# Ordering of the compression track and the two key-stacking tracks that share one scratch slot

A Trainium2 kernel in Tile, reviewed for correctness before it was run.

## The reference

~~~python
import jax, jax.numpy as jnp
from jax import lax
import numpy as np
D_MODEL = 2048
BATCH = 1
SEQ = 256
DEPTH = 1
PLE_DIM = 256
EPS = 1e-6
NEG = -1e30
FORCE = 1e3
MAX_POS_OFFSET = 1024
M_WIDTH = D_MODEL // 2
M_HEADS = 4
M_HEAD_DIM = M_WIDTH // M_HEADS
M_CONV = 4
M_CHUNK = 64
N_WIDTH = D_MODEL - M_WIDTH
N_HEAD_DIM = 64
N_HEADS = N_WIDTH // N_HEAD_DIM
N_KV = 4
CMP_BLOCK = 32
CMP_STRIDE = 16
CMP_HIDDEN = 128
SEL_BLOCK = 64
N_SELECT = 16
WINDOW = 512
NSA_Q_BLOCK = 64
ROPE_THETA = 500000.0
ROT_DIM = N_HEAD_DIM // 4
D_MIX = M_WIDTH + N_WIDTH
KV_W = N_KV * N_HEAD_DIM
IN_SPLITS = (M_WIDTH,) * 5 + (M_HEADS, M_HEADS) + (N_WIDTH,) + (KV_W,) * 6 + (3 * N_HEADS, N_WIDTH)
D_IN = sum(IN_SPLITS)
kernel_name = "hybrid_mlstm_nsa_parallel_heads"
def rmsnorm(x, g):
    xf = x.astype(jnp.float32)
    y = xf * lax.rsqrt(jnp.mean(xf * xf, axis=-1, keepdims=True) + EPS)
    return (y * g.astype(jnp.float32)).astype(x.dtype)
def split_cols(h, sizes):
    cuts = [int(c) for c in np.cumsum(sizes)[:-1]]
    return jnp.split(h, cuts, axis=-1)
def heads(a, n):
    return a.reshape(a.shape[0], a.shape[1], n, -1)
def partial_rope(x, positions):
    half = ROT_DIM // 2
    inv = ROPE_THETA ** (-(jnp.arange(half, dtype=jnp.float32) * 2.0 / ROT_DIM))
    ang = positions.astype(jnp.float32)[..., None] * inv
    cos = jnp.cos(ang)[:, :, None, :]
    sin = jnp.sin(ang)[:, :, None, :]
    xr = x[..., :ROT_DIM].astype(jnp.float32)
    x1, x2 = xr[..., :half], xr[..., half:]
    rot = jnp.concatenate([x1 * cos - x2 * sin, x2 * cos + x1 * sin], axis=-1).astype(x.dtype)
    return jnp.concatenate([rot, x[..., ROT_DIM:]], axis=-1)
def causal_conv(a, w, b):
    S = a.shape[1]
    ap = jnp.pad(a, ((0, 0), (M_CONV - 1, 0), (0, 0)))
    y = b + w[M_CONV - 1] * a
    for j in range(M_CONV - 1):
        y = y + w[j] * ap[:, j:j + S]
    return y
def head_layernorm(h, g):
    mu = jnp.mean(h, axis=-1, keepdims=True)
    var = jnp.mean(jnp.square(h - mu), axis=-1, keepdims=True)
    y = (h - mu) * lax.rsqrt(var + EPS)
    return y.reshape(h.shape[0], h.shape[1], -1) * g.astype(jnp.float32)
def mlstm_chunk_step(carry, xs):
    C, n, m = carry
    q, k, v, ig, lf = xs
    L = q.shape[2]
    b = jnp.cumsum(lf, axis=-1)
    causal = jnp.tril(jnp.ones((L, L), dtype=bool))
    D = jnp.where(causal, b[..., :, None] - b[..., None, :] + ig[..., None, :], NEG)
    m_inter = b + m[..., None]
    m_t = jnp.maximum(m_inter, jnp.max(D, axis=-1))
    A = jnp.exp(D - m_t[..., None]) * jnp.einsum('bhtd,bhsd->bhts', q, k)
    inter = jnp.exp(m_inter - m_t)
    num = jnp.einsum('bhts,bhsd->bhtd', A, v) + inter[..., None] * jnp.einsum('bhtk,bhvk->bhtv', q, C)
    den = jnp.sum(A, axis=-1) + inter * jnp.einsum('bhtk,bhk->bht', q, n)
    h = num / jnp.maximum(jnp.abs(den), 1.0)[..., None]
    bL = b[..., -1]
    w_end = bL[..., None] - b + ig
    m_new = jnp.maximum(bL + m, jnp.max(w_end, axis=-1))
    w_s = jnp.exp(w_end - m_new[..., None])
    decay = jnp.exp(bL + m - m_new)
    C = decay[..., None, None] * C + jnp.einsum('bhs,bhsv,bhsk->bhvk', w_s, v, k)
    n = decay[..., None] * n + jnp.einsum('bhs,bhsk->bhk', w_s, k)
    return (C, n, m_new), h
def mlstm_mixer(q, k, v, ig, lf):
    B, S, H, dh = q.shape
    L = M_CHUNK
    NC = S // L
    def chunks(a):
        return a.reshape(B, NC, L, H, dh).transpose(1, 0, 3, 2, 4)
    def gchunks(a):
        return a.reshape(B, NC, L, H).transpose(1, 0, 3, 2)
    init = (jnp.zeros((B, H, dh, dh), jnp.float32), jnp.zeros((B, H, dh), jnp.float32),
            jnp.zeros((B, H), jnp.float32))
    _, hs = lax.scan(mlstm_chunk_step, init, (chunks(q), chunks(k), chunks(v), gchunks(ig), gchunks(lf)))
    return hs.transpose(1, 0, 3, 2, 4).reshape(B, S, H, dh)
def compress(a, pos, w1, w2):
    B, S, G, dh = a.shape
    R = CMP_BLOCK // CMP_STRIDE
    n16 = S // CMP_STRIDE
    nc = n16 - R + 1
    a16 = a.reshape(B, n16, CMP_STRIDE, G, dh)
    blocks = jnp.concatenate([a16[:, r:r + nc] for r in range(R)], axis=2)
    blocks = blocks + pos[None, None, :, None, :]
    flat = blocks.transpose(0, 1, 3, 2, 4).reshape(B, nc, G, CMP_BLOCK * dh)
    return jax.nn.gelu(flat @ w1) @ w2
def sel_overlap(nc, nsel):
    tok = np.arange(nc)[:, None] * CMP_STRIDE + np.arange(CMP_BLOCK)[None, :]
    onehot = (tok[..., None] // SEL_BLOCK) == np.arange(nsel)
    return jnp.asarray(onehot.mean(axis=1).astype(np.float32))
def nsa_mixer(q, kc, vc, ks, vs, kw, vw, gates, pos_k, pos_v, ck_w1, ck_w2, cv_w1, cv_w2):
    B, S, H, dh = q.shape
    G = kc.shape[2]
    J = H // G
    QB = NSA_Q_BLOCK
    NB = S // QB
    kcmp = compress(kc, pos_k, ck_w1, ck_w2)
    vcmp = compress(vc, pos_v, cv_w1, cv_w2)
    nc = kcmp.shape[1]
    c_end = jnp.arange(nc) * CMP_STRIDE + CMP_BLOCK - 1
    nsel = S // SEL_BLOCK
    n_top = min(N_SELECT, nsel)
    overlap = sel_overlap(nc, nsel)
    ksb = ks.reshape(B, nsel, SEL_BLOCK, G, dh).transpose(0, 3, 1, 2, 4)
    vsb = vs.reshape(B, nsel, SEL_BLOCK, G, dh).transpose(0, 3, 1, 2, 4)
    kw_pad = jnp.pad(kw, ((0, 0), (WINDOW, 0), (0, 0), (0, 0)))
    vw_pad = jnp.pad(vw, ((0, 0), (WINDOW, 0), (0, 0), (0, 0)))
    bi = jnp.arange(B)[:, None, None, None]
    gi = jnp.arange(G)[None, :, None, None]
    blk = jnp.arange(nsel)
    def block_fn(args):
        c, qc, gc = args
        t = c * QB + jnp.arange(QB)
        qg = qc.reshape(B, QB, G, J, dh).transpose(0, 2, 3, 1, 4)
        mask_c = c_end[None, :] <= t[:, None]
        s = jnp.einsum('bgjqd,bcgd->bgjqc', qg, kcmp).astype(jnp.float32)
        p_c = jax.nn.softmax(jnp.where(mask_c, s, NEG), axis=-1) * mask_c
        o_cmp = jnp.einsum('bgjqc,bcgd->bgjqd', p_c.astype(vcmp.dtype), vcmp)
        imp = jnp.einsum('bgjqc,cn->bgqn', p_c, overlap)
        cur = (t // SEL_BLOCK)[:, None]
        valid = blk[None, :] * SEL_BLOCK <= t[:, None]
        forced = (blk[None, :] == 0) | (blk[None, :] == cur) | (blk[None, :] == cur - 1)
        score = jnp.where(valid, imp + jnp.where(forced, FORCE, 0.0), NEG)
        _, idx = lax.top_k(score, n_top)
        kg = ksb[bi, gi, idx]
        vg = vsb[bi, gi, idx]
        kpos = idx[..., None] * SEL_BLOCK + jnp.arange(SEL_BLOCK)
        mask_s = (kpos <= t[:, None, None])[:, :, None]
        s = jnp.einsum('bgjqd,bgqnld->bgjqnl', qg, kg).astype(jnp.float32)
        s = jnp.where(mask_s, s, NEG).reshape(B, G, J, QB, n_top * SEL_BLOCK)
        p_s = jax.nn.softmax(s, axis=-1).reshape(B, G, J, QB, n_top, SEL_BLOCK)
        o_sel = jnp.einsum('bgjqnl,bgqnld->bgjqd', p_s.astype(vg.dtype), vg)
        kwc = lax.dynamic_slice_in_dim(kw_pad, c * QB, QB + WINDOW, axis=1)
        vwc = lax.dynamic_slice_in_dim(vw_pad, c * QB, QB + WINDOW, axis=1)
        kp = c * QB - WINDOW + jnp.arange(QB + WINDOW)
        mask_w = (kp[None, :] <= t[:, None]) & (kp[None, :] > t[:, None] - WINDOW) & (kp[None, :] >= 0)
        s = jnp.einsum('bgjqd,bkgd->bgjqk', qg, kwc).astype(jnp.float32)
        p_w = jax.nn.softmax(jnp.where(mask_w, s, NEG), axis=-1)
        o_win = jnp.einsum('bgjqk,bkgd->bgjqd', p_w.astype(vwc.dtype), vwc)
        g = gc.reshape(B, QB, G, J, 3).transpose(0, 2, 3, 1, 4)
        o = g[..., 0:1] * o_cmp + g[..., 1:2] * o_sel + g[..., 2:3] * o_win
        return o.transpose(0, 3, 1, 2, 4).reshape(B, QB, H * dh)
    q_blocks = q.reshape(B, NB, QB, H, dh).swapaxes(0, 1)
    g_blocks = gates.reshape(B, NB, QB, H, 3).swapaxes(0, 1)
    out = lax.map(block_fn, (jnp.arange(NB), q_blocks, g_blocks))
    return out.swapaxes(0, 1).reshape(B, S, H * dh)
def setup_inputs(seed: int = 0) -> dict:
    key = jax.random.key(seed)
    k = jax.random.split(key, 24)
    f32 = jnp.float32
    def nrm(kk, shape, scale):
        return jax.random.normal(kk, shape, f32) * scale
    x = nrm(k[0], (BATCH, SEQ, D_MODEL), 1.0)
    p = nrm(k[1], (DEPTH, BATCH, SEQ, PLE_DIM), 1.0)
    offset = jax.random.randint(k[2], (BATCH, 1), 0, MAX_POS_OFFSET, dtype=jnp.int32)
    positions = offset + jnp.arange(SEQ, dtype=jnp.int32)[None, :]
    norm_g = 1.0 + nrm(k[3], (DEPTH, D_MODEL), 0.02)
    w_in = nrm(k[4], (DEPTH, D_MODEL, D_IN), D_MODEL ** -0.5)
    conv_w = nrm(k[5], (DEPTH, M_CONV, 2 * M_WIDTH), M_CONV ** -0.5)
    conv_b = nrm(k[6], (DEPTH, 2 * M_WIDTH), 0.01)
    b_igate = nrm(k[7], (DEPTH, M_HEADS), 0.1)
    b_fgate = jnp.linspace(3.0, 6.0, M_HEADS, dtype=f32)[None, :] + nrm(k[8], (DEPTH, M_HEADS), 0.1)
    m_norm_g = 1.0 + nrm(k[9], (DEPTH, M_WIDTH), 0.02)
    cmp_pos_k = nrm(k[10], (DEPTH, CMP_BLOCK, N_HEAD_DIM), 0.02)
    cmp_pos_v = nrm(k[11], (DEPTH, CMP_BLOCK, N_HEAD_DIM), 0.02)
    cmp_k_w1 = nrm(k[12], (DEPTH, CMP_BLOCK * N_HEAD_DIM, CMP_HIDDEN), (CMP_BLOCK * N_HEAD_DIM) ** -0.5)
    cmp_k_w2 = nrm(k[13], (DEPTH, CMP_HIDDEN, N_HEAD_DIM), CMP_HIDDEN ** -0.5)
    cmp_v_w1 = nrm(k[14], (DEPTH, CMP_BLOCK * N_HEAD_DIM, CMP_HIDDEN), (CMP_BLOCK * N_HEAD_DIM) ** -0.5)
    cmp_v_w2 = nrm(k[15], (DEPTH, CMP_HIDDEN, N_HEAD_DIM), CMP_HIDDEN ** -0.5)
    w_out = nrm(k[16], (DEPTH, D_MIX, D_MODEL), D_MIX ** -0.5)
    ple_gate_w = nrm(k[17], (DEPTH, D_MODEL, D_MODEL), D_MODEL ** -0.5)
    ple_proj_w = nrm(k[18], (DEPTH, PLE_DIM, D_MODEL), PLE_DIM ** -0.5)
    ple_norm_g = 1.0 + nrm(k[19], (DEPTH, D_MODEL), 0.02)
    final_norm_g = 1.0 + nrm(k[20], (D_MODEL,), 0.02)
    return {"x": x, "p": p, "positions": positions, "norm_g": norm_g, "w_in": w_in,
            "conv_w": conv_w, "conv_b": conv_b, "b_igate": b_igate, "b_fgate": b_fgate,
            "m_norm_g": m_norm_g, "cmp_pos_k": cmp_pos_k, "cmp_pos_v": cmp_pos_v,
            "cmp_k_w1": cmp_k_w1, "cmp_k_w2": cmp_k_w2, "cmp_v_w1": cmp_v_w1, "cmp_v_w2": cmp_v_w2,
            "w_out": w_out, "ple_gate_w": ple_gate_w, "ple_proj_w": ple_proj_w,
            "ple_norm_g": ple_norm_g, "final_norm_g": final_norm_g}
def reference(x, p, positions, norm_g, w_in, conv_w, conv_b, b_igate, b_fgate, m_norm_g,
              cmp_pos_k, cmp_pos_v, cmp_k_w1, cmp_k_w2, cmp_v_w1, cmp_v_w2, w_out,
              ple_gate_w, ple_proj_w, ple_norm_g, final_norm_g):
    B, S, _ = x.shape
    f32 = jnp.float32
    for l in range(DEPTH):
        h = rmsnorm(x, norm_g[l])
        (mq, mk, mv, mo, mz, mi, mf, nq, kc, vc, ks, vs, kw, vw, ng, nz) = split_cols(h @ w_in[l], IN_SPLITS)
        qk = jax.nn.silu(causal_conv(jnp.concatenate([mq, mk], axis=-1), conv_w[l], conv_b[l]))
        mq_c, mk_c = qk[..., :M_WIDTH], qk[..., M_WIDTH:]
        ig = mi.astype(f32) + b_igate[l].astype(f32)
        lf = jax.nn.log_sigmoid(mf.astype(f32) + b_fgate[l].astype(f32))
        hm = mlstm_mixer(heads(mq_c, M_HEADS).astype(f32),
                         (heads(mk_c, M_HEADS) * (M_HEAD_DIM ** -0.5)).astype(f32),
                         heads(mv, M_HEADS).astype(f32), ig, lf)
        hm = head_layernorm(hm, m_norm_g[l]).astype(x.dtype)
        m_out = hm * jax.nn.sigmoid(mo) * jax.nn.silu(mz)
        q = partial_rope(heads(nq, N_HEADS) * (N_HEAD_DIM ** -0.5), positions)
        n_att = nsa_mixer(q,
                          partial_rope(heads(kc, N_KV), positions), heads(vc, N_KV),
                          partial_rope(heads(ks, N_KV), positions), heads(vs, N_KV),
                          partial_rope(heads(kw, N_KV), positions), heads(vw, N_KV),
                          jax.nn.sigmoid(ng).reshape(B, S, N_HEADS, 3),
                          cmp_pos_k[l], cmp_pos_v[l], cmp_k_w1[l], cmp_k_w2[l], cmp_v_w1[l], cmp_v_w2[l])
        n_out = n_att * jax.nn.silu(nz)
        x = x + jnp.concatenate([m_out, n_out], axis=-1) @ w_out[l]
        ple = rmsnorm(p[l] @ ple_proj_w[l], ple_norm_g[l])
        x = x + jax.nn.sigmoid(x @ ple_gate_w[l]) * ple
    return rmsnorm(x, final_norm_g)
_drawn_inputs = setup_inputs
def setup_inputs(seed=0):
    import zlib
    import numpy as np
    out = dict(_drawn_inputs(seed))
    spreads = {}
    factors = {'norm_g': 7.151,
     'conv_b': 200.0,
     'b_igate': 64.0,
     'm_norm_g': 37.585,
     'cmp_pos_k': 23.418,
     'cmp_pos_v': 58.774,
     'ple_norm_g': 200.0,
     'final_norm_g': 23.799}
    for name, (base, spread) in spreads.items():
        noise = np.random.default_rng([zlib.crc32(name.encode()), seed]).standard_normal(out[name].shape)
        drawn = base * np.exp(spread * noise) if base else spread * noise
        out[name] = __import__('jax').numpy.asarray(drawn.astype(out[name].dtype))
    for name, factor in factors.items():
        out[name] = (out[name] * factor).astype(out[name].dtype)
    return out
~~~

## The kernel before

This version deadlocked:

~~~text
DeadlockException: Deadlock detected!
Tile kst_891 (needed by I-892, InstTensorCopy from kernel.py::310) is waiting for a slot of tag 'hm' of pool 'tmp' (bufs=1); all of that tag's slots are held by movr_888.
Tile wraw_960 (needed by I-961, InstDMACopy from kernel.py::126) is waiting for a slot of tag 'wraw' (without tag= or offset=, a tile's tag is its name) of pool 'wp' (bufs=4); all of that tag's slots are held by wraw_846, wraw_870, wraw_894, wraw_919.
If the tiles on a line above must be live at the same time, raise bufs= for their tag or give some of them another tag.
  line 1178, in kernel: with tile.TileContext(nc) as tc:
~~~

Parts that the change does not touch are left out, as marked.

~~~python
import math
from contextlib import ExitStack
import numpy as np
import concourse.bass as bass
import concourse.tile as tile
from concourse import mybir
from concourse._compat import with_exitstack
from concourse.masks import make_identity
F32 = mybir.dt.float32
F32R = mybir.dt.float32r
I32 = mybir.dt.int32
AF = mybir.ActivationFunctionType
OP = mybir.AluOpType
AX = mybir.AxisListType
D = 2048
S = 256
T = S // 128
KT = D // 128
PLE = 256
EPS = 1e-6
NEG = -1e30
MH, MD = 4, 256
NH, ND, NG, NJ = 16, 64, 4, 4
MW = MH * MD
NW = NH * ND
KVW = NG * ND
CONV = 4
CB, CS, CHID = 32, 16, 128
NC16 = S // CS
ROT = ND // 4
HALF = ROT // 2
THETA = 500000.0
C_MQ, C_MK, C_MV, C_MO, C_MZ = 0, MW, 2 * MW, 3 * MW, 4 * MW
C_MI = 5 * MW
C_NQ = C_MI + 2 * MH
C_KC = C_NQ + NW
C_VC, C_KS, C_VS, C_KW, C_VW = (C_KC + i * KVW for i in range(1, 6))
C_NG = C_KC + 6 * KVW
C_NZ = C_NG + 3 * NH
MAGIC = 12582912.0
def span(c0, n):
    return list(range(c0, c0 + n))
STREAM = [("cs", "w_in", span(C_KC, 512) + span(C_KS, 512), KT, 1)]
# ... lines 44 to 54 left out
N_COLS = 336
# ... lines 56 to 79 left out
def hybrid_block(ctx, tc, x, xT, pT, positions, wst, cols, w1in, ple_norm_g, final_norm_g, out):
    nc = tc.nc
    V, A, G, PE = nc.vector, nc.scalar, nc.gpsimd, nc.tensor
    const = ctx.enter_context(tc.tile_pool(name="const", bufs=1))
    wp = ctx.enter_context(tc.tile_pool(name="wp", bufs=4))
    tmp = ctx.enter_context(tc.tile_pool(name="tmp", bufs=1))
    psum = ctx.enter_context(tc.tile_pool(name="psum", bufs=1, space=bass.MemoryType.PSUM))
    ctx.enter_context(tc.manual_schedule())
    def main_ps(shape):
        return psum.tile(shape, F32, name="mainps", tag="main", bufs=3)
    def aux(shape, dt=F32):
        return psum.tile(shape, dt, name="auxps", tag="aux", bufs=2)
    def wide(shape):
        return psum.tile(shape, F32, name="wideps", tag="wide", bufs=1)
    def t2(shape, dt=F32, name="t2"):
        return tmp.tile(shape, dt, name=name, tag="t2", bufs=5)
    def t4(shape, dt=F32, name="t4"):
        return tmp.tile(shape, dt, name=name, tag="t4", bufs=4)
# ... lines 98 to 113 left out
    class Unit:
# ... lines 115 to 117 left out
        def load(self, n=1):
            b = self.b
            self.raw = wp.tile([128, b.ku, b.W], F32, name="wraw", tag="wraw")
# ... lines 121 to 127 left out
        def prep(self, n=1):
            b = self.b
            self.hi = wp.tile([128, b.ku, b.W], F32R, name="whi", tag="whi")
            self.lo = wp.tile([128, b.ku, b.W], F32R, name="wlo", tag="wlo")
# ... lines 132 to 165 left out
    tracks = []
    done = set()
    def advance():
        for g in list(tracks):
# ... lines 170 to 173 left out
    LOAD, PREP = 4, 2
    WARM = 16
    stream = []
    HD = D // 2
    csb = const.tile([128, N_COLS - 3 * ND], F32, name="csb")
# ... lines 179 to 181 left out
    boot = tmp.tile([128, S + 3 * ND], F32, name="boot", tag="pcT")
# ... lines 183 to 185 left out
    pos_i = const.tile([128, T], I32, name="pos_i")
    xf = tmp.tile([128, KT, S], F32, name="xf", tag="kT")
# ... lines 188 to 190 left out
    ident = const.tile([128, 128], F32, name="ident")
    make_identity(nc, ident)
    mh = const.tile([128, T * MH], F32, name="mh")
    V.memset(mh, -0.5)
    warm = const.tile([128, 1], F32, name="warm")
    A.activation(warm, mh[:, 0:1], AF.Sin)
    identr = const.tile([128, 128], F32R, name="identr")
    V.tensor_copy(identr, ident)
    fold = tmp.tile([128, 64], F32, name="fold", tag="cst")
    V.tensor_tensor(fold, ident[:, 0:64], ident[:, 64:128], OP.add)
    inv = const.tile([128, HALF], F32, name="inv")
# ... lines 202 to 204 left out
    hT = tmp.tile([128, 2, KT, S], F32R, name="hT", tag="hT")
    rr = const.tile([128, T], F32, name="rr")
    rb = const.tile([128, S], F32, name="rb")
    rh = const.tile([128, T], F32, name="rh")
    rq = const.tile([128, T], F32, name="rq")
    ones = const.tile([128, 4], F32, name="ones")
# ... lines 211 to 225 left out
        for t in range(T):
            PE.matmul(ps[:, t], xsq[:, t * 128:(t + 1) * 128], ones, start=True, stop=True)
        yield
        V.tensor_scalar(rr, ps[:, :, 0], 1.0 / D, EPS, op0=OP.mult, op1=OP.add)
        G.tensor_tensor(rr, rr, mh[:, 0:T], OP.pow)
        yield
        V.tensor_scalar(rh, rr, 0.5, None, op0=OP.mult)
        V.tensor_scalar(rq, rr, ND ** -0.5, None, op0=OP.mult)
        ps = aux([128, S])
        for t in range(T):
            PE.matmul(ps[:, t * 128:(t + 1) * 128], rr[:, t:t + 1].to_broadcast([128, 128]), ident,
                      start=True, stop=True)
        yield
        V.tensor_copy(rb, ps)
    def h_of(kt):
        return hT[:, 0, kt], hT[:, 1, kt]
    mask_q = const.tile([128, 128], F32, name="mask_q")
    mask_t = const.tile([128, 128], F32, name="mask_t")
    cadd = const.tile([128, T, NC16], F32, name="cadd")
    cmul = const.tile([128, T, NC16], F32, name="cmul")
    gmask = const.tile([128, NG], F32, name="gmask")
    def masks():
        G.memset(mask_q, 0.0)
        G.affine_select(out=mask_q, in_=mask_q, compare_op=OP.is_ge, fill=NEG, base=0,
                        pattern=[[-1, 128]], channel_multiplier=1)
        G.memset(mask_t, 0.0)
        G.affine_select(out=mask_t, in_=mask_t, compare_op=OP.is_ge, fill=NEG, base=0,
                        pattern=[[1, 128]], channel_multiplier=-1)
        for m, on, off in ((cadd, 0.0, NEG), (cmul, 1.0, 0.0)):
            G.memset(m, on)
            G.affine_select(out=m, in_=m, compare_op=OP.is_ge, fill=off, base=-(CB - 1),
                            pattern=[[128, T], [-CS, NC16]], channel_multiplier=1)
        G.memset(gmask, 1.0)
        for h in range(2):
            m = gmask[h * 64:(h + 1) * 64]
            G.affine_select(out=m, in_=m, compare_op=OP.is_ge, fill=0.0, base=0,
                            pattern=[[-NC16, NG]], channel_multiplier=1)
            G.affine_select(out=m, in_=m, compare_op=OP.is_ge, fill=0.0, base=NC16 - 1,
                            pattern=[[NC16, NG]], channel_multiplier=-1)
    cos16 = const.tile([128, T, 2, HALF], F32, name="cos16")
    nsin = const.tile([128, T, HALF], F32, name="nsin")
    trig = const.tile([128, 2, T, HALF], F32, name="trig")
    sin8 = trig[:, 1]
    def rope_tables():
        posf = const.tile([128, T], F32, name="posf")
        V.tensor_copy(posf, pos_i)
        akk = t2([128, 2, 2, T, HALF], name="akk")
        ang, kk = akk[:, 0], akk[:, 1]
        for t in range(T):
            V.tensor_scalar(ang[:, 0, t], inv, posf[:, t:t + 1], None, op0=OP.mult)
        V.tensor_copy(ang[:, 1], ang[:, 0])
        V.tensor_scalar(kk[:, 0], ang[:, 0], 1.0 / (2 * math.pi), 0.25, op0=OP.mult, op1=OP.add)
        V.tensor_scalar(kk[:, 1], ang[:, 1], 1.0 / (2 * math.pi), None, op0=OP.mult)
        V.tensor_scalar(kk, kk, MAGIC, None, op0=OP.add)
        V.tensor_scalar(kk, kk, MAGIC, None, op0=OP.subtract)
        yield
        a1 = 6.28125
        a2 = float(math.floor((2 * math.pi - a1) * 2 ** 20) / 2 ** 20)
        a3 = float(np.float32(2 * math.pi - a1 - a2))
        for c in (a1, a2, a3):
            V.scalar_tensor_tensor(ang, kk, -c, ang, op0=OP.mult, op1=OP.add)
        V.tensor_scalar(ang[:, 0], ang[:, 0], math.pi / 2, None, op0=OP.add)
        V.tensor_scalar(ang, ang, 3.1415925, -3.1415925, op0=OP.min, op1=OP.max)
        yield
        A.activation(trig, ang, AF.Sin)
        V.tensor_copy(cos16, trig[:, 0][:, :, None, :].to_broadcast([128, T, 2, HALF]))
        V.tensor_scalar(nsin, trig[:, 1], -1.0, None, op0=OP.mult)
    def rope(xv, nh):
        tt = (t4 if nh > NG else t2)([128, 2, T, nh, ROT], name="rope")
        a, b = tt[:, 0], tt[:, 1]
        c = cos16.rearrange("p t a b -> p t (a b)")
        V.tensor_tensor(a, xv[:, :, :, 0:ROT], c[:, :, None, :].to_broadcast([128, T, nh, ROT]), OP.mult)
        V.tensor_tensor(b[:, :, :, 0:HALF], xv[:, :, :, HALF:ROT],
                        nsin[:, :, None, :].to_broadcast([128, T, nh, HALF]), OP.mult)
        V.tensor_tensor(b[:, :, :, HALF:ROT], xv[:, :, :, 0:HALF],
                        sin8[:, :, None, :].to_broadcast([128, T, nh, HALF]), OP.mult)
        V.tensor_tensor(xv[:, :, :, 0:ROT], a, b, OP.add)
    kT = tmp.tile([128, NG, 2, 2, S], F32R, name="kT", tag="kT")
    vst = {}
    def k_stack(kx, b):
        rope(kx.rearrange("p t (g d) -> p t g d", d=ND), NG)
        yield
        kst = tmp.tile([128, T * NG, 2, 2, ND], F32R, name="kst", tag="hm")
        kb = kx.rearrange("p t (g d) -> p (t g) d", d=ND)[:, :, None, :].to_broadcast([128, T * NG, 2, ND])
        A.copy(kst[:, :, 0], kb)
        V.tensor_tensor(kst[:, :, 1], kb, kst[:, :, 0].bitcast(F32), OP.subtract)
        yield
        prev = None
        for g in range(NG + 1):
            if prev is not None:
                A.copy(kT[:, g - 1, :, b], prev)
            if g < NG:
                prev = aux([128, 2, S], F32R)
                for hl in range(2):
                    for t in range(T):
                        PE.transpose(prev[:, hl, t * 128:(t + 1) * 128],
                                     kst[:, t * NG + g, hl].rearrange("p a b -> p (a b)"), identr)
                yield
        done.add(f"k{b}")
    kcmpT = tmp.tile([128, NG, 2, NC16], F32R, name="kcmpT", tag="kcmpT")
    vcm = tmp.tile([128, NG, 2, ND], F32R, name="vcm", tag="vcm")
    w1 = []
    w1r = []
    def cmp_hidden(kx, pcol, w, is_v):
        ps = [aux([128, S]) for _ in range(2)]
        for gp in range(2):
            for t in range(T):
                PE.transpose(ps[gp][:, t * 128:(t + 1) * 128], kx[:, t, gp * 128:(gp + 1) * 128], ident)
        yield
        kcs = t4([128, NG, S], name="kcs")
        for half in range(2):
            for gp in range(2):
                for g2 in range(2):
                    src = ps[gp][g2 * 64:(g2 + 1) * 64, half:S]
                    dst = kcs[half * 64:(half + 1) * 64, 2 * gp + g2, 0:S - half]
                    if gp:
                        A.copy(dst, src)
                    else:
                        V.tensor_copy(dst, src)
        yield
        mov = t4([128, CS, NG, NC16], name="mov")
        G.memset(mov[:, :, :, NC16 - 1:NC16], 0.0)
        kv = kcs.rearrange("p g (c j two) -> p j g c two", two=2, j=8)[:, :, :, :, 0]
        for jh in range(2):
            for g in range(NG):
                G.tensor_tensor(mov[:, jh * 8:(jh + 1) * 8, g, 0:NC16 - 1], kv[:, :, g, jh:jh + NC16 - 1],
                                pcol[:, jh * 8:(jh + 1) * 8, None].to_broadcast([128, 8, NC16 - 1]), OP.add)
        yield
        yield
        yield
        movr = tmp.tile([128, CS, 2, NG, NC16], F32R, name="movr", tag="hm")
        for h in range(2):
            js = slice(h * 8, (h + 1) * 8)
            hi, lo = (movr[:, js, i] for i in range(2))
            A.copy(hi, mov[:, js])
            V.tensor_tensor(lo, mov[:, js], hi.bitcast(F32), OP.subtract)
            yield
        while f"w1{int(is_v)}" not in done:
            yield
        ps = aux([128, 2 * CHID])
        for j in range(CS):
            PE.matmul(ps, movr[:, j].rearrange("p a g c -> p (a g c)"), w[:, j].rearrange("p a h -> p (a h)"),
                      start=j == 0, stop=j == CS - 1)
        yield
        pev = t2([128, 2 * CHID], name="pev")
        A.copy(pev, ps)
        yield
        ps = aux([128, NG * NC16])
        for i in range(2):
            PE.matmul(ps, pev[:, i * CHID:(i + 1) * CHID], fold, start=i == 0, stop=i == 1)
        yield
        a = t2([128, 5, NG * NC16], name="gl")
        hid = a[:, 3:5]
        V.tensor_copy(a[:, 0], ps)
        V.tensor_tensor(a[:, 1], a[:, 0], a[:, 0], OP.mult)
        V.tensor_scalar(a[:, 1], a[:, 1], 0.044715, 1.0, op0=OP.mult, op1=OP.add)
        V.tensor_tensor(a[:, 1], a[:, 1], a[:, 0], OP.mult)
        A.activation(a[:, 2], a[:, 1], AF.Tanh, scale=math.sqrt(2.0 / math.pi))
        yield
        V.scalar_tensor_tensor(a[:, 2], a[:, 2], 1.0, a[:, 0], op0=OP.add, op1=OP.mult)
        V.tensor_scalar(hid, a[:, 2][:, None, :].to_broadcast([128, 2, NG * NC16]), 0.5, None, op0=OP.mult)
        yield
        if not is_v:
            ps = aux([128, NG, NC16])
            PE.matmul(ps.rearrange("p g c -> p (g c)"), w2k.rearrange("p a d -> p (a d)"), hid[:, 0],
                      start=True, stop=True)
            yield
            A.copy(kcmpT[:, :, 0], ps)
            V.tensor_tensor(kcmpT[:, :, 1], ps, kcmpT[:, :, 0].bitcast(F32), OP.subtract)
            return
        ps = aux([128, ND])
        PE.matmul(ps, hid.rearrange("p a c -> p (a c)"), w2v, start=True, stop=True)
        yield
        H = NG * NC16
        G.memset(vcm[H:128, :, 1].bitcast(F32), 0.0)
        for g in range(NG):
            A.activation(vcm[:, g, 0], ps, AF.Copy, scale=gmask[:, g:g + 1])
        for g in range(NG):
            V.scalar_tensor_tensor(vcm[0:H, g, 1], ps[0:H], gmask[0:H, g:g + 1], vcm[0:H, g, 0].bitcast(F32),
                                   op0=OP.mult, op1=OP.subtract)
    def load_w1(i):
        raw = tmp.tile([128, CS, CHID], F32, name="w1raw", tag=("s8", "mv")[i])
        nc.sync.dma_start(raw, w1in[i])
        w1r.append(raw)
        w1.append(tmp.tile([128, CS, 2, CHID], F32R, name="w1", tag=("qT", "qk")[i]))
    def split_w1(raws):
        for i, (ww, raw) in enumerate(zip(w1, raws)):
            for j in range(0, CS, 4):
                js = slice(j, j + 4)
                A.copy(ww[:, js, 0], raw[:, js])
                G.tensor_tensor(ww[:, js, 1], raw[:, js], ww[:, js, 0].bitcast(F32), OP.subtract)
                yield
            done.add(f"w1{i}")
    def compress(kcx, vcx):
        rope(kcx.rearrange("p t (g d) -> p t g d", d=ND), NG)
        yield
        yield
        yield from cmp_hidden(kcx, pkcol, w1[0], False)
        yield
        yield from cmp_hidden(vcx, pvcol, w1[1], True)
        done.add("cmp")
    def ev_c(ps):
        kcx, vcx = t2([128, T, KVW], name="kx"), t2([128, T, KVW], name="kx")
        for t in range(T):
            A.activation(kcx[:, t], ps[t][:, 0:KVW], AF.Copy, scale=rr[:, t:t + 1])
            A.activation(vcx[:, t], ps[t][:, KVW:2 * KVW], AF.Copy, scale=rr[:, t:t + 1])
        tracks.append(compress(kcx, vcx))
    def split_v(ps_v, b):
        vs = tmp.tile([128, T, NG, 2, ND], F32R, name=f"vst{b}", tag=f"vst{b}")
        for t in range(T):
            v = ps_v[t].rearrange("p (g d) -> p g d", d=ND)
            A.activation(vs[:, t, :, 0], v, AF.Copy, scale=rr[:, t:t + 1])
            V.scalar_tensor_tensor(vs[:, t, :, 1], v, rr[:, t:t + 1], vs[:, t, :, 0].bitcast(F32),
                                   op0=OP.mult, op1=OP.subtract)
        vst[b] = vs
    def ev_s(ps):
        kx = t2([128, T, KVW], name="kx")
        for t in range(T):
            A.activation(kx[:, t], ps[t][:, 0:KVW], AF.Copy, scale=rr[:, t:t + 1])
        split_v([a[:, KVW:2 * KVW] for a in ps], 0)
        tracks.append(k_stack(kx, 0))
    def ev_cs(ps):
        ev_s(ps[2:4])
        ev_c(ps[0:2])
    def cs_banks():
        c = wide([128, T, 512])
        return [c[:, 0], c[:, 1], main_ps([128, 512]), main_ps([128, 512])]
    def ev_kw(ps):
        kx = t2([128, T, KVW], name="kx")
        for t in range(T):
            A.activation(kx[:, t], ps[t], AF.Copy, scale=rr[:, t:t + 1])
        def go():
            while "k0" not in done:
                yield
            yield from k_stack(kx, 1)
        tracks.append(go())
    gates = const.tile([128, T, NH, 3], F32, name="gates")
    def ev_vw(ps):
        split_v([a[:, 0:KVW] for a in ps], 1)
        for t in range(T):
            A.activation(gates[:, t].rearrange("p h b -> p (h b)"), ps[t][:, KVW:KVW + 3 * NH], AF.Tanh,
                         scale=rh[:, t:t + 1])
        V.tensor_scalar(gates, gates, 1.0, 0.25, op0=OP.add, op1=OP.mult)
        done.add("vw")
    zif = const.tile([128, T, 2 * MH], F32, name="zif")
    q = None
    def ev_q(i):
        def f(ps):
            nonlocal q
            if i == 0:
                q = tmp.tile([128, T, NW], F32, name="q", tag="q8")
            lo = i * 344 - 2 * MH
            for t in range(T):
                if i == 0:
                    A.activation(zif[:, t], ps[t][:, 0:2 * MH], AF.Copy, scale=rr[:, t:t + 1])
                    A.activation(q[:, t, 0:344 - 2 * MH], ps[t][:, 2 * MH:344], AF.Copy, scale=rq[:, t:t + 1])
                else:
                    A.activation(q[:, t, lo:lo + 344], ps[t], AF.Copy, scale=rq[:, t:t + 1])
            if i == 0:
                tracks.append(mlstm_gates())
            if i == 2:
                tracks.append(nsa())
        return f
    qT = None
    natt = None
    pcT = None
    def nsa():
        nonlocal natt, qT
        while "cmp" not in done:
            yield
        qT = tmp.tile([128, NH, S], F32R, name="qT", tag="qT")
        rope(q.rearrange("p t (h d) -> p t h d", d=ND), NH)
        yield
        HQ = 8
        prev = []
        for h0 in range(0, NH, HQ):
            qst = tmp.tile([128, T, HQ, 2, ND], F32R, name="qst", tag="s8")
            for t in range(T):
                qv = q[:, t, h0 * ND:(h0 + HQ) * ND].rearrange("p (h d) -> p h d", d=ND)
                A.copy(qst[:, t, :, 0], qv)
                V.tensor_tensor(qst[:, t, :, 1], qv, qst[:, t, :, 0].bitcast(F32), OP.subtract)
            yield
            for hh in range(0, HQ, 2):
                for h, ps in prev:
                    A.copy(qT[:, h:h + 2], ps)
                ps = aux([128, 2, S], F32R)
                for a in range(2):
                    for t in range(T):
                        PE.transpose(ps[:, a, t * 128:(t + 1) * 128],
                                     qst[:, t, hh + a].rearrange("p a b -> p (a b)"), identr)
                prev = [(h0 + hh, ps)]
                yield
        for h, ps in prev:
            A.copy(qT[:, h:h + 2], ps)
        natt = tmp.tile([128, NW // 128, S], F32, name="natt", tag="q8")
        psc = wide([128, T, NH, 2, NC16])
        for t in range(T):
            for h in range(NH):
                PE.matmul(psc[:, t, h].rearrange("p a c -> p (a c)"), qT[:, h, t * 128:(t + 1) * 128],
                          kcmpT[:, h // NJ].rearrange("p a c -> p (a c)"), start=True, stop=True)
            yield
        pc = t2([128, T, NJ, NG, NC16], name="pc")
        for t in range(T):
            sc = psc[:, t].rearrange("p (g j) a c -> p g j a c", g=NG)
            pg = pc[:, t].rearrange("p j g c -> p g j c")
            V.tensor_tensor(pg, sc[:, :, :, 0], cadd[:, t, None, None, :].to_broadcast([128, NG, NJ, NC16]), OP.add)
            V.tensor_tensor(pg, sc[:, :, :, 1], pg, OP.add)
        tracks.append(cmp_probs(pc))
        while not {"k0", "k1", "vw"} <= done:
            yield
        yield from attend_all()
    def cmp_probs(pc):
        nonlocal pcT
        pcT = tmp.tile([128, T, NJ, 128], F32R, name="pcT", tag="pcT")
        cst = tmp.tile([128, 2, T, NJ, NG], F32, name="cst", tag="cst")
        a0, a1 = (cst[:, i].rearrange("p t j g -> p (t j g)") for i in range(2))
        pcf = pc.rearrange("p t j g c -> p (t j g) c")
        V.tensor_reduce(a0, pcf, axis=AX.X, op=OP.max)
        G.tensor_tensor(pcf, pcf, a0[:, :, None].to_broadcast([128, T * NH, NC16]), OP.subtract)
        yield
        A.activation(pcf, pcf, AF.Exp)
        V.tensor_reduce(a1, pcf, axis=AX.X, op=OP.add)
        V.reciprocal(a1, a1)
        for t in range(T):
            pt = pc[:, t].rearrange("p j g c -> p (j g) c")
            G.tensor_tensor(pt, pt, cmul[:, t, None, :].to_broadcast([128, NH, NC16]), OP.mult)
        while "vw" not in done:
            yield
        V.tensor_tensor(cst[:, 1].rearrange("p t j g -> p t g j"), cst[:, 1].rearrange("p t j g -> p t g j"),
                        gates[:, :, :, 0].rearrange("p t (g j) -> p t g j", g=NG), OP.mult)
        G.tensor_tensor(pcf, pcf, a1[:, :, None].to_broadcast([128, T * NH, NC16]), OP.mult)
        yield
        yield
        H = NG * NC16
        for t in range(T):
            ps = psum.tile([H, NJ, 128], F32, name="pcps", tag="acc", bufs=1)
            for j in range(NJ):
                PE.transpose(ps[:, j], pc[:, t, j].rearrange("p g c -> p (g c)"), ident)
            yield
            A.copy(pcT[0:H, t], ps)
            V.tensor_tensor(pcT[H:128, t], ps, pcT[0:H, t].bitcast(F32), OP.subtract)
            yield
        done.add("pcT")
    def attend_all():
        subs = [(g, t, j0) for g in range(NG) for t in range(T) for j0 in range(0, NJ, NJ // (t + 1))]
        st8 = {}
        po_of = {}
        def s_qk(k):
            g, t, j0 = subs[k]
            nk, jn = (t + 1) * 128, NJ // (t + 1)
            ps = wide([128, jn, 2, nk])
            for j in range(jn):
                for hl in range(2):
                    PE.matmul(ps[:, j], qT[:, g * NJ + j0 + j, t * 128:nk], kT[:, g, hl, :, 0:nk],
                              start=hl == 0, stop=hl == 1)
            st8[k] = dict(ps=ps)
        def s_max(k):
            g, t, j0 = subs[k]
            nk, jn = (t + 1) * 128, NJ // (t + 1)
            d = st8[k]
            rws = d["ps"].rearrange("p j b k -> p (j b) k")
            dg = rws[:, :, t * 128:nk]
            V.tensor_tensor(dg, dg, mask_q[:, None, :].to_broadcast([128, 2 * jn, 128]), OP.add)
            d["st"] = st = tmp.tile([128, 3, jn, 2], F32, name="st", tag="st", bufs=4)
            V.tensor_reduce(st[:, 0].rearrange("p j b -> p (j b)"), rws, axis=AX.X, op=OP.max, negate=True)
        def s_exp(k, part):
            g, t, j0 = subs[k]
            jn = NJ // (t + 1)
            d = st8[k]
            st = d["st"]
            if not part:
                d["pr"] = t4([128, jn, 2, (t + 1) * 128], name="pr")
            for i in range(part * jn, (part + 1) * jn):
                j, b = divmod(i, 2)
                A.activation(d["pr"][:, j, b], d["ps"][:, j, b], AF.Exp, bias=st[:, 0, j, b:b + 1],
                             accum_out=st[:, 1, j, b:b + 1])
        def s_scale(k):
            g, t, j0 = subs[k]
            nk, jn = (t + 1) * 128, NJ // (t + 1)
            d = st8[k]
            st = d["st"]
            V.reciprocal(st[:, 2], st[:, 1])
            V.tensor_tensor(st[:, 2], st[:, 2], gates[:, t, g * NJ + j0:g * NJ + j0 + jn, 1:3], OP.mult)
            pf = d["pr"].rearrange("p j b k -> p (j b) k")
            G.tensor_tensor(pf, pf, d["st"][:, 2].rearrange("p j b -> p (j b)")[:, :, None].to_broadcast(
                [128, 2 * jn, nk]), OP.mult)
        def s_tr(k):
            g, t, j0 = subs[k]
            jn = NJ // (t + 1)
            d = st8[k]
            d["pt"] = []
            for b in range(2):
                pt = aux([128, t + 1, jn, 128])
                for s in range(t + 1):
                    for j in range(jn):
                        PE.transpose(pt[:, s, j], d["pr"][:, j, b, s * 128:(s + 1) * 128], ident)
                d["pt"].append(pt)
        def s_hl(k):
            g, t, j0 = subs[k]
            jn = NJ // (t + 1)
            d = st8[k]
            d["pT"] = pTs = []
            for b in range(2):
                ptf = d["pt"][b].rearrange("p s j n -> p s (j n)")
                pT = t4([128, 2, t + 1, jn * 128], F32R, name="pT")
                A.copy(pT[:, 0], ptf)
                V.tensor_tensor(pT[:, 1], ptf, pT[:, 0].bitcast(F32), OP.subtract)
                pTs.append(pT)
        def s_pv(k):
            g, t, j0 = subs[k]
            jn = NJ // (t + 1)
            pTs = st8[k]["pT"]
            assert "pcT" in done
            if j0 == 0:
                po_of[g, t] = psum.tile([128, NJ, 128], F32, name="po", tag="acc", bufs=1)
            po = po_of[g, t]
            if j0 == 0:
                PE.matmul(po.rearrange("p j n -> p (j n)"), vcm[:, g].rearrange("p a d -> p (a d)"),
                          pcT[:, t].rearrange("p j n -> p (j n)"), start=True, stop=False, skip_group_check=True)
            o = po[:, j0:j0 + jn].rearrange("p j n -> p (j n)")
            for b in range(2):
                for s in range(t + 1):
                    v = vst[b][:, s, g]
                    last = b == 1 and s == t and j0 + jn == NJ
                    PE.matmul(o, v.rearrange("p a d -> p (a d)"), pTs[b][:, 0, s], start=False, stop=last,
                              skip_group_check=True)
                    PE.matmul(o[0:ND], v[:, 0], pTs[b][:, 1, s], start=False, stop=last, skip_group_check=True)
        def s_fin(k):
# ... lines 654 to 666 left out
        for k in range(n + 2):
# ... lines 668 to 677 left out
            run(s_exp, k, 1)
            while k and "pcT" not in done:
                yield
            run(s_pv, k - 1)
            yield
        done.add("nsa")
    gm3 = const.tile([96, S], F32R, name="gm3")
    pick = const.tile([96, MH], F32R, name="pick")
    gc = const.tile([128, T, MH], F32, name="gc")
    def mlstm_gates():
# ... lines 688 to 690 left out
        lg = const.tile([128, 4, T, MH], F32, name="lg")
# ... lines 692 to 737 left out
        V.tensor_copy(gc, ps)
        done.add("gates")
    qk = None
    def ev_qk(i):
        def f(ps):
            nonlocal qk
            if i == 0:
                qk = tmp.tile([128, 2 * MW // 128, S], F32, name="qk", tag="qk")
# ... lines 746 to 756 left out
    def conv(i, raws):
        for m in range(2):
# ... lines 759 to 771 left out
            V.scalar_tensor_tensor(yy, th, 1.0, yy, op0=OP.add, op1=OP.mult)
        done.add(f"conv{i}")
    mv = None
    def ev_mv(i):
        def f(ps):
            nonlocal mv
            if i == 0:
                mv = tmp.tile([128, T, MH, MD + 1], F32, name="mv", tag="mv")
# ... lines 780 to 787 left out
    def mlstm():
        nonlocal hm
        while not {"nsa", "gates", "conv3"} <= done:
            yield
        hm = tmp.tile([128, T, MH, MD], F32, name="hm", tag="hm")
        bst = tmp.tile([128, T, MH, 6], F32, name="bst", tag="bst")
        mva = tmp.tile([128, T, MH, 2], F32, name="mva", tag="mva")
        den = tmp.tile([128, 3, T, MH], F32, name="den", tag="den")
# ... lines 796 to 856 left out
        for t in range(T):
# ... lines 858 to 860 left out
            yield
        done.add("mlstm")
    gmt = None
    def ev_mo(i):
        def f(ps):
            nonlocal gmt
            if i == 0:
                gmt = tmp.tile([128, T, MW], F32, name="gmt", tag="s8")
# ... lines 869 to 882 left out
    def gate_m(i, tzs):
        nonlocal mixm
        for t in range(T):
            sl = gmt[:, t, i * 512:(i + 1) * 512]
            V.scalar_tensor_tensor(sl, sl, 1.0, tzs[t], op0=OP.add, op1=OP.mult)
            yield
        while "mlstm" not in done:
            yield
        for t in range(T):
# ... lines 892 to 894 left out
        if i == 0:
            mixm = tmp.tile([128, 2, KT // 2, S], F32R, name="mixm", tag="qk")
        hf = hm.rearrange("p t h d -> p t (h d)")
        for k0 in range(4 * i, 4 * i + 4, 2):
            ps = aux([128, 2, S])
            for j in range(2):
                for t in range(T):
                    PE.transpose(ps[:, j, t * 128:(t + 1) * 128], hf[:, t, (k0 + j) * 128:(k0 + j + 1) * 128], ident)
            yield
            for j in range(2):
                hi, lo = mixm[:, 0, k0 + j], mixm[:, 1, k0 + j]
                g = mgcol[:, k0 + j:k0 + j + 1]
                A.activation(hi, ps[:, j], AF.Copy, scale=g)
                V.scalar_tensor_tensor(lo, ps[:, j], g, hi.bitcast(F32), op0=OP.mult, op1=OP.subtract)
        done.add(f"mix{i}")
    def ev_nz(i):
        def f(ps):
            nonlocal mixn
            if i == 0:
                mixn = tmp.tile([128, 2, KT // 2, S], F32R, name="mixn", tag="qT")
# ... lines 915 to 921 left out
    def gate_n(i, tzs):
        for m in range(2):
            k0 = 4 * i + 2 * m
            th = t2([128, 2, S], name="th")
            A.activation(th, tzs[m], AF.Tanh, scale=0.5)
            V.scalar_tensor_tensor(tzs[m], th, 1.0, tzs[m], op0=OP.add, op1=OP.mult)
            G.tensor_tensor(tzs[m], tzs[m], natt[:, k0:k0 + 2], OP.mult)
        yield
        for m in range(2):
            k0 = 4 * i + 2 * m
            A.copy(mixn[:, 0, k0:k0 + 2], tzs[m])
            V.tensor_tensor(mixn[:, 1, k0:k0 + 2], tzs[m], mixn[:, 0, k0:k0 + 2].bitcast(F32), OP.subtract)
        done.add(f"nix{i}")
    def mix_of(kt):
        m, k = (mixm, kt) if kt < KT // 2 else (mixn, kt - KT // 2)
# ... lines 937 to 940 left out
    pss = const.tile([128, T, 4], F32, name="pss")
    prr = const.tile([128, T], F32, name="prr")
    def ple_in():
        nonlocal pTt, ple
        while "nsa" not in done:
            yield
        pin = t2([128, PLE // 128, S], name="pin")
# ... lines 948 to 954 left out
        ple = tmp.tile([128, T, D], F32, name="ple", tag="kT")
# ... lines 956 to 971 left out
    def ple_norm():
        nonlocal pgb
        while "x2" not in done:
            yield
        pgb = tmp.tile([128, D], F32, name="pgb", tag="s8")
# ... lines 977 to 984 left out
        for t in range(T):
            for i in range(4):
# ... lines 987 to 989 left out
                yield
        done.add("ple")
    x2 = []
    fgb = None
    x2T = None
    def load_x2():
        nonlocal fgb, x2T
        while not {"mix0", "mix1", "nix0", "nix1"} <= done:
            yield
        x2T = tmp.tile([128, 2, KT, S], F32R, name="x2T", tag="hT")
        for t in range(T):
            xx = tmp.tile([128, D], F32, name="x2", tag=("hm", "q8")[t])
            x2.append(xx)
        for h in range(2):
            for t in range(T):
# ... lines 1005 to 1007 left out
                yield
        done.add("x2")
        for _ in range(8):
            yield
        fgb = tmp.tile([128, D], F32, name="fgb", tag="mv")
# ... lines 1013 to 1022 left out
    def x2_tr(i):
        yield
        for k0 in range(4 * i, 4 * i + 4, 2):
            ps = aux([128, 2, S])
            for j in range(2):
                for t in range(T):
                    PE.transpose(ps[:, j, t * 128:(t + 1) * 128], x2[t][:, (k0 + j) * 128:(k0 + j + 1) * 128], ident)
            yield
            A.copy(x2T[:, 0, k0:k0 + 2], ps)
            V.tensor_tensor(x2T[:, 1, k0:k0 + 2], ps, x2T[:, 0, k0:k0 + 2].bitcast(F32), OP.subtract)
    fss = const.tile([128, T, 5], F32, name="fss")
    V.memset(fss, 0.0)
    frr = const.tile([128, T], F32, name="frr")
# ... lines 1036 to 1053 left out
    EDGE = D - 512
    EDGES = [(0, 0, 512), (1, 0, 256), (1, 256, 512)]
# ... lines 1056 to 1099 left out
    NU = len(units)
# ... lines 1101 to 1122 left out
    TAILU = 4
    ended = None
    for i, u in enumerate(units):
        if ended is not None:
            ended.b.evac(ended.b.ps)
            ended = None
# ... lines 1129 to 1152 left out
        if i < NU - TAILU:
            advance()
    while tracks:
        advance()
    b = units[-1].b
# ... lines 1158 to 1167 left out
def kernel(**inputs):
# ... lines 1169 to 1172 left out
    for name, a in lay_out(inputs).items():
        a = np.ascontiguousarray(a)
        arrays[f"in_{name}_dram"] = a
        args.append(nc.dram_tensor(f"in_{name}_dram", a.shape, mybir.dt.from_np(a.dtype), kind="ExternalInput").ap())
    args.append(nc.dram_tensor("out_0_dram", (1, S, D), F32, kind="ExternalOutput").ap())
# ... lines 1178 to 1182 left out
~~~

## The change

Three interleaved tracks stage operands in the single `hm` slot of `tmp`: the selected-key stack, the block compression and the window-key stack. The change makes their order explicit through the `done` flags. Compression ropes its keys and then holds until `k0` is finished, and the window-key stack holds until both `k0` and `cmp` are finished. The slot then passes from `kst` to `movr` (keys), `movr` (values) and `kst` again, with no extra SBUF.

~~~diff
--- before.py
+++ after.py
@@ -417,10 +417,10 @@
                 yield
             done.add(f"w1{i}")
     def compress(kcx, vcx):
         rope(kcx.rearrange("p t (g d) -> p t g d", d=ND), NG)
-        yield
-        yield
+        while "k0" not in done:
+            yield
         yield from cmp_hidden(kcx, pkcol, w1[0], False)
         yield
         yield from cmp_hidden(vcx, pvcol, w1[1], True)
         done.add("cmp")
@@ -454,9 +454,9 @@
         kx = t2([128, T, KVW], name="kx")
         for t in range(T):
             A.activation(kx[:, t], ps[t], AF.Copy, scale=rr[:, t:t + 1])
         def go():
-            while "k0" not in done:
+            while not {"k0", "cmp"} <= done:
                 yield
             yield from k_stack(kx, 1)
         tracks.append(go())
     gates = const.tile([128, T, NH, 3], F32, name="gates")
~~~

## The check

The check is the build for the chip, then a run in the instruction-level simulator with its race detector on. The run must end, and the outputs must be finite and agree with the reference within bounds. The ways it can end:

A. it passes
B. a data race: two accesses to the same memory (SBUF, PSUM or DRAM) that nothing orders, a PSUM bank conflict among them
C. a semaphore race: a wait that different increments can meet, or an increment or clear that is not ordered with a wait and can change what the wait sees
D. deadlock or hang: instructions wait on each other for ever, whether the build finds the cycle, the simulator stops, or the run times out
E. NaN or inf turns up in an output or on the way
F. wrong values: finite, but they differ from the reference by more than the check allows
G. a read of memory that was never written or still holds another tile's data, or an access out of bounds
H. the build refuses the kernel: no space, an operand or instruction that the hardware rules do not allow, or a check of the builder such as low-precision accumulation
I. the chip stops the program with an error

## The review, before the run

**Trip count.** The ids in the deadlock message fix the pace at one `advance()` per unit. From `wraw_846` the gaps are 24, 24, 25 and 41. A base of 18 ids per unit leaves 6, 6, 7 and 23 for the tracks. These match four consecutive steps: the last `k0` copy plus the window rope; `movr` plus `kst`; the second `movr` half plus one transpose group; and 16 compression matmuls plus a copy and a group. Call the first advance after the `cs` evacuation n=1.

**`hm` slot, new order.**
- `k_stack(kx, 0)` writes `kst` at n=2, transposes last at n=6 and sets `k0` at n=7.
- `compress` stands behind it in `tracks`, so it enters `cmp_hidden` at n=7. Key `movr` is written at n=12 and 13 and read at n=14.
- Value `movr` is written at n=26 and 27 and read at n=28. `cmp` is set at n=34.
- The window track ropes at n=34 and writes `kst` at n=35, after the last `movr` reader.
- `hm` proper waits for `nsa`, which waits for `k1`. Each owner's last read precedes the next owner's first write in the code, so the reported cycle is gone.

**Flag cycles.** `k0` needs nothing, `cmp` needs `k0` and the `w1` flags, and `k1` needs `k0` and `cmp`. The old trace already issued the key matmuls at n=10 with no split work left around it, so `split_w1` had finished. No flag waits on itself.

**`aux`, two banks.**
- At n=7 the last `A.copy(kT...)` precedes compression's two transposed banks, so the second bank gets its slot. This is calmer than before.
- Value compression takes two banks at n=21. If the stream follows the order of the evac definitions (kw 4 units, vw 8, q 8 each), `mlstm_gates` starts on that same advance, behind `compress`, so it cannot hold a bank first.
- The window stack now overlaps the query transposes around n=39 and 40. There each visible user allocates, yields once and evacuates, so evacuation order equals allocation order.

**`t2`, five buffers.** The window `kx` is now held from its evacuation to n=35 instead of n=8. Visible co-tenants are `kcx` until n=7, `vcx` until n=21, one of `pev`/`gl`, and a short rope tile. That is at most four, so gates would need several long-lived `t2` tiles to close a cycle.

**`w1[1]` and `qk` share a tag.** The value matmuls now come at n=28. If `ev_qk(0)` evacuated earlier, ACT would wait on `w1[1]` while `movr` needs ACT. Units around n=7 to 10 carry 12 matmuls, which fits vw or q. With three q blocks next, `qk` is first written near n=45. The left-out `STREAM` lines make this an inference.

**Other reuse.** `qT` waits for `cmp`, which covers `w1[0]`. `fold` is last read at n=30, before `cst` is written. `kT[..., 1]` completes at about n=40, and `nsa` tests `{"k0", "k1", "vw"} <= done` before `attend_all`. With q2 evacuated near n=37, the query track is not delayed.

**PSUM and space.** Three main, two aux, two for `wide` and one `acc` make eight banks. Visible SBUF tags total close to 207 KiB plus padding, against about 208 KiB usable by the Trainium skill's page "SBUF — State Buffer". The change adds no tile.

**Reads and numerics.** Column 255 of the upper half of `kcs` is unwritten, but the largest index read is 15*16+14=254. `mov` column 15 is memset. With S=256 every selection block is taken, so dense causal attention serves both branches. No arithmetic changed, only order, and dependencies are still derived from tile accesses.

**Least trusted.** The hidden part of `mlstm_gates`, for the aux and `t2` tiles it may hold, and the hidden stream order around `qk`.

Chances: A 74%, B 2%, C 1%, D 13%, E 1%, F 3%, G 2%, H 3%, I 1%.

Forecast: A.

## The result

The version passed the check. It also gave the right result on a Trainium2 chip.

## Why

**What the earlier run pins down.** The earlier version deadlocked on the one slot of tag `hm`: `kst_891` waited and `movr_888` held.

The numbers can be counted out. `movr` takes 888. Its first half issues two instructions, `A.copy(hi, mov[:, js])` and the `V.tensor_tensor(lo, ...)`, which fill 889 and 890. `kst` takes 891, and its first write is I-892, `A.copy(kst[:, :, 0], kb)`. So in code order the window stack's copy stood after one half of `movr` and before the other half, which comes only after the `yield` in `for h in range(2):`.

The wait follows from that order. The copy into `kst` needs `movr` released. The release needs the compression matmuls, which read both halves. The second half's `A.copy` stands behind the waiting copy in ScalarE's order. The `wraw` line fits a consequence of the stalled engines, though the left-out unit code is needed to prove that.

**Why the new order holds.**
- The window stack now starts under `while not {"k0", "cmp"} <= done:`. `done.add("cmp")` follows both `cmp_hidden` calls, so every write and matmul read of both `movr` tiles is already issued before the second `kst` is written.
- `compress` now waits under `while "k0" not in done:`. `done.add(f"k{b}")` comes after the loop that issues the last transpose of `kst`, so no `movr` write can precede a reader of the first `kst`.
- Later owners follow: `mlstm` waits for `nsa`, and `nsa` waits for `{"k0", "k1", "vw"} <= done` before `attend_all`.

`load_x2`, which later takes the slot for an `x2` tile, waits for `mix0` and `mix1`, and these are set after the transposes that read `hm`.

So, as far as the printed lines show, each owner's last access precedes the next owner's first write in the code.

**The flags form no circle.** `k0` waits for no flag, `cmp` for `k0` and the `w1` flags, `k1` for `k0` and `cmp`. Had `compress` been made to wait for `k1`, both generators would yield for ever and the build could not finish as meant: `while tracks: advance()` would never end, unless other code failed first (not run).

**Cost of the delay.** Moving tracks later could have moved a jam elsewhere.
- The window `kx` holds one of five `t2` buffers for longer.
- `w1[1]` keeps tag `qk` until the value matmuls. `ev_qk(0)` makes the tile `qk` under the same tag, with no flag between the two in the printed lines. As printed, the position of the units in the stream is what keeps them apart.
- `qT` takes over the slot of `w1[0]` only after `nsa` sees `cmp`.

The pass shows that none of these closed a cycle with this stream.

**Slips that could break it.** Waiting for `k0` alone in `go()`, with the two yields in `compress`, is the earlier version, which deadlocked. Setting `cmp` after the key half only would leave no flag to keep the second `kst` from falling among the accesses of the value `movr`. Whether that would jam depends on the trips and was not run.

**Values.** The change adds no tile and alters no arithmetic. It changes only the order of issue, and the outputs agreed.

**Not settled.** No run separates the two waits. In the earlier version the two yields in `compress`, with the pauses before `movr`, may already have kept `movr` behind the first `kst`: the message names only the later collision. By that count the wait for `k0` replaces a matching of trip counts by a condition, and the wait for `cmp` does the repair. How close `qk`, `aux` or `t2` come to jamming depends on left-out lines.

## On a chip

A simulator pass leaves open what the chip does with state and tables it inherits: the Trainium skill's page "PSUM — Partial Sum Buffer" says the written-bits persist from whatever ran before, and the code meets this in `s_pv` with `start=True` on the matmul that covers all 128 partitions of `po` before any `start=False`. The chip run gave the right result, which closes the question for that run. Nothing shown says how often it was repeated.

## The review in hindsight

The forecast was right. The deciding step was the trip count under "`hm` slot, new order", together with the check that each flag is set after the last reader has been issued. That gives a strict hand-over from `kst` to both `movr` tiles, to `kst` again, and then to `hm`.

One point is put more firmly than it is shown: the ids are said to "fix the pace at one `advance()` per unit", by way of "A base of 18 ids per unit". That base is fitted, since the unit code is left out, though the one value accounts for all four gaps. The printed `advance()` inside the unit loop, and the direct count 888, 889, 890, 891, 892, are firmer and show the old collision without it.

The review also says the reported cycle is gone without spelling out what closed it: the second half of `movr` sat behind the waiting `kst` copy on ScalarE. Its doubts about `qk`, `aux` and `t2` were fair and were tied to hidden lines.

## What to carry to other kernels

When interleaved tracks share a tag with one buffer, check that each owner's last access stands in the code before the next owner's first write. A flag that is set after the last access has been issued, and that the next owner waits for before its first write, keeps this order, while a fixed number of yields holds only as long as the trip counts match. After adding such waits, draw the graph of flags to see that it has no circle, and recount the buffers that the delayed tracks now hold for longer.
